# A change to a kernel

A Trainium2 kernel in raw Bass. Each change is traced through the code before it is run; then its result is given, and at the end why.

## The inputs

From the reference program:

~~~python
D_MODEL = 1024
BATCH = 1
SEQ = 1024
DEPTH = 1
DEC_BATCH = 1
DEC_SEQ = 32
PAST_LEN = 256
CHUNK = 64
D_SSM = D_MODEL // 2
SSM_GROUP_DIM = 16
SSM_GROUPS = D_SSM // SSM_GROUP_DIM
SSM_STATE = 64
D_POOL = D_MODEL // 2
POOL_WINDOWS = (2, 4, 8, 16)
POOL_GROUPS = len(POOL_WINDOWS)
POOL_GROUP_DIM = D_POOL // POOL_GROUPS
POOL_OUT_DIM = D_MODEL // POOL_GROUPS
POOL_MAXW = max(POOL_WINDOWS)
POOL_HIST = POOL_MAXW - 1
D_FF = 2816
D_IN_PROJ = D_SSM + D_POOL + 2 * D_MODEL
EPS = 1e-6
DT_MIN = 1e-3
DT_MAX = 1e-1
kernel_name = "gated_s5_pool_macaron_stream_step"
~~~

The reference program's inputs, by name, type and shape:

~~~text
x_prompt: float32 [1, 1024, 1024]
x_sample: float32 [1, 32, 1024]
state_ssm_re: float32 [1, 1, 32, 64]
state_ssm_im: float32 [1, 1, 32, 64]
cache_pool: float32 [1, 1, 15, 512]
ffn1_pre_g: float32 [1, 1024]
ffn1_w_in: float32 [1, 1024, 5632]
ffn1_w_out: float32 [1, 2816, 1024]
ffn1_post_g: float32 [1, 1024]
mix_pre_g: float32 [1, 1024]
w_in: float32 [1, 1024, 3072]
b_in: float32 [1, 3072]
ssm_lambda_re: float32 [1, 32, 64]
ssm_lambda_im: float32 [1, 32, 64]
ssm_log_step: float32 [1, 32]
ssm_b_re: float32 [1, 32, 64, 16]
ssm_b_im: float32 [1, 32, 64, 16]
ssm_c_re: float32 [1, 32, 16, 64]
ssm_c_im: float32 [1, 32, 16, 64]
ssm_d: float32 [1, 512]
ssm_w_glu: float32 [1, 512, 2048]
ssm_b_glu: float32 [1, 2048]
pool_w: float32 [1, 4, 128, 256]
pool_scale: float32 [1, 1024]
w_out: float32 [1, 1024, 1024]
mix_post_g: float32 [1, 1024]
ffn2_pre_g: float32 [1, 1024]
ffn2_w_in: float32 [1, 1024, 5632]
ffn2_w_out: float32 [1, 2816, 1024]
ffn2_post_g: float32 [1, 1024]
~~~

## The kernel

This version passes the check below. Parts that the changes do not touch are left out, as marked.

~~~python
from contextlib import ExitStack
from math import pi, sqrt
import numpy as np
import concourse.bass as bass
from concourse import mybir
F32 = mybir.dt.float32
F32R = mybir.dt.float32r
I32 = mybir.dt.int32
ACT = mybir.ActivationFunctionType
ALU = mybir.AluOpType
ds = bass.ds
P = 128
D = 1024
DT = D // P
DFF = 2816
HT = DFF // P
SEQ, DEC = 1024, 32
L = 8
KP, KS = SEQ // L, DEC // L
K = KP + KS
T = L * K
NB = 3
BW = T // NB
G, GC, NS = 32, 16, 64
NPAIR = G // 2
DS = 512
HIST = 15
EPS = 1e-6
RAW_SLOTS, SPLIT_SLOTS = 3, 3
WU = D
V_PRE1, V_POST1, V_PREM, V_POSTM, V_PRE2, V_POST2, V_PSC, V_BIN, V_BGLU, V_D = 0, 8, 16, 24, 32, 40, 48, 56, 80, 96
# ... lines 32 to 36 left out
def of(f, x):
    if not isinstance(x, Along):
        return f(x)
    v = [f(x.a * k + x.b) for k in range(x.n)]
    step = v[1] - v[0]
    assert all(q - p == step for p, q in zip(v, v[1:])), v
    return v[0] if step == 0 else x.i * step + v[0]
class Plan:
    def __init__(self):
        self.unit, self.block, self.last = {}, {}, []
        self.n = 0
    def add(self, key, units, blocks_of_unit, together=False):
        self.unit[key], self.block[key] = len(self.last), self.n
        for _ in range(units):
            self.n += 0 if together else blocks_of_unit
            self.last.append(self.n)
        if together:
            self.n += blocks_of_unit
            for u in range(units):
                self.last[-1 - u] = self.n
def groups(n):
    order = [("in", 0), ("in", 1)]
    for g in range(2, n):
        order += [("out", g - 2), ("in", g)]
# ... lines 61 to 71 stand in the diff
                plan.add(("fin", 3), 4, NB * DT, True)
            else:
                plan.add(("glu" if what == "in" else "merge", g), 2, *((NB,) if what == "in" else (NB * DT, True)))
# ... lines 75 to 83 left out
def layer(nc, a, outs):
    (y_prompt, y_sample, re_prompt, im_prompt, pool_prompt, re_sample, im_sample, pool_sample) = outs
    ctx = ExitStack()
    with ctx:
        def sb(name, shape, dt=F32, on=ctx):
            return on.enter_context(nc.sbuf_tensor(name, shape, dt))
        def sem(name):
            return ctx.enter_context(nc.semaphore(name))
# ... lines 92 to 94 left out
        u_dram = scratch("u_dram", (4, P, T))
        gate_dram = scratch("gate_dram", (2 * DT, P, T))
# ... lines 97 to 102 left out
        rstd = sb("rstd", [P, T])
        ident = sb("ident", [P, P])
        ones = sb("ones", [P, P])
        vecs = sb("vecs", [P, P])
# ... lines 107 to 115 left out
        z_hi = sb("z_hi", [P, DT, T], F32R)
        z_lo = sb("z_lo", [P, DT, T], F32R)
# ... lines 118 to 129 left out
        with ExitStack() as s:
            srow = sb("srow", [P, P], F32, s)
            crow = sb("crow", [P, 2, 4, 2, NS], F32, s)
            lsrow = sb("lsrow", [P, 2], F32, s)
            sp_ = sb("sp_", [P, 80], F32, s)
# ... lines 135 to 140 left out
            cc = sb("cc", [P, 2, NPAIR, GC], F32, s)
# ... lines 142 to 147 left out
            hrow = sb("hrow", [16, DS], F32, s)
            hcol = sb("hcol", [P, 4, 16], F32, s)
# ... lines 150 to 161 left out
            bst = sb("bst", [P, 6], F32, s)
# ... lines 163 to 171 left out
            up = sb("up", [P, 4 * T], F32, s)
# ... lines 173 to 175 left out
        mt = [ta[:, 0, :], ta[:, 1, :], tb[:, 0, :]]
        og = [tb[:, 1, :], std[:, :], rpost[:, :]]
        prow = mtmp[0:16].rearrange("p a b c -> p (a b c)")[:, 0:2 * DS].rearrange("p (w d) -> p w d", w=2)
        bank = [ctx.enter_context(nc.psum_tensor(f"bank{i}", [P, 512], F32)) for i in range(8)]
        PA, PB, PC = bank[0:3], bank[3:6], bank[6:8]
        w_loaded = [sem(f"w_loaded{i}") for i in range(RAW_SLOTS)]
        glu_value_loaded = sem("glu_value_loaded")
        w_hi_done, w_ready, pe_block = sem("w_hi_done"), sem("w_ready"), sem("pe_block")
        const_ready, vec_loaded = sem("const_ready"), sem("vec_loaded")
        vec_mm, vec_ready = sem("vec_mm"), sem("vec_ready")
        x_loaded = [sem(f"x_loaded{i}") for i in range(9)]
        x_turned, x_dve, x_act = sem("x_turned"), sem("x_dve"), sem("x_act")
        sq_done, sum_done, stat_done, std_done, recip_done = (sem(n) for n in ("sq_done", "sum_done", "stat_done", "std_done", "recip_done"))
        zhi_done, z_ready, h_done, t_done = sem("zhi_done"), sem("z_ready"), sem("h_done"), sem("t_done")
        acc_zero, acc_done = sem("acc_zero"), sem("acc_done")
        in_free, ta_done, silu_done, h_mul, hid_hi_done, hid_ready, out_free = (
# ... lines 192 to 197 stand in the diff
        m_stored = [sem(f"m_stored{b}") for b in range(NB)]
        pq_ready, prep_mm, prep_ev = sem("pq_ready"), sem("prep_mm"), sem("prep_ev")
        taps_stored, toep_loaded, ur_loaded = sem("taps_stored"), sem("toep_loaded"), sem("ur_loaded")
        e_mm, e_read, hb_ready, y_mm, y_ev, gelu_in, sig_done, y_full, y_stored = (
            sem(n) for n in ("e_mm", "e_read", "hb_ready", "y_mm", "y_ev", "gelu_in", "sig_done", "y_full", "y_stored"))
        y_loaded = [sem(f"y_loaded{j}") for j in range(4)]
        y_hi_done, y_ready, pooled, pl_hi_done, pl_ready = sem("y_hi_done"), sem("y_ready"), sem("pooled"), sem("pl_hi_done"), sem("pl_ready")
        hist_mm, hist_ev, tail_ready, last_mm, last_ev = sem("hist_mm"), sem("hist_ev"), sem("tail_ready"), sem("last_mm"), sem("last_ev")
        gp_loaded = [sem(f"gp_loaded{i}") for i in range(2)]
        gp_stored = [sem(f"gp_stored{i}") for i in range(2)]
# ... lines 208 to 213 left out
        block = ctx.enter_context(nc.Block())
        cols = lambda b: slice(b * BW, (b + 1) * BW)
        def fin_group(ph):
            return (MG if ph == 3 else FG) - 2
        def unit_source(key, g, q):
            if isinstance(key, tuple) and key[0] in (1, 2):
                f, what = key
                if what == "in":
                    c = of(lambda x: (2 * x + q // 2) * P + (q % 2) * DFF, g)
                    return a[f"ffn{f}_w_in"].rearrange("(k p) n -> p k n", p=P)[:, :, ds(c, P)], "k"
                return a[f"ffn{f}_w_out"][ds(of(lambda x: (2 * x + q) * P, g), P), :], None
# ... lines 225 to 232 stand in the diff
            if key == "glu":
                c = (2 * g + q) * P
                return a["ssm_w_glu"].rearrange("(k p) (h n) -> p k h n", p=P, h=2)[:, :, :, c:c + P], "kh"
# ... lines 236 to 245 stand in the diff
                dst = dst.rearrange("p (k n) -> p k n", k=DT)
            elif form == "g":
                dst = dst.rearrange("p (g o) -> p g o", g=4)
            elif form == "kh":
                dst = dst.rearrange("p (k h n) -> p k h n", k=4, h=2)
                sp.dma_start(dst[:, :, 0, :], src[:, :, 0, :]).then_inc(glu_value_loaded, 16)
                sp.wait_ge(glu_value_loaded, 16 * (2 * g + q + 1))
                sp.dma_start(dst[:, :, 1, :], src[:, :, 1, :]).then_inc(w_loaded[slot], 16)
                return
            sp.dma_start(dst, src).then_inc(w_loaded[slot], 16)
# ... lines 256 to 258 left out
        def split_place(u):
# ... lines 260 to 263 left out
            slot = of(lambda x: x % SPLIT_SLOTS, u)
            free = of(lambda x: plan.last[x - SPLIT_SLOTS], u) if isinstance(u, Along) or u >= SPLIT_SLOTS else 0
            return w_hi[:, slot, :], w_lo[:, slot, :], raw, free
        def split_hi(act, u):
            hi, _, raw, free = split_place(u)
            act.wait_ge(w_loaded[of(lambda x: x % RAW_SLOTS, u)], of(loaded_value, u))
            if isinstance(u, Along) or u >= SPLIT_SLOTS:
                act.wait_ge(pe_block, free)
            nc.scalar.activation(hi, raw, ACT.Copy).then_inc(w_hi_done, 1)
        def split_lo(dve, u):
            hi, lo, raw, _ = split_place(u)
            dve.wait_ge(w_hi_done, of(lambda x: x + 1, u))
            nc.vector.tensor_tensor(lo, raw, hi.bitcast(F32), ALU.subtract).then_inc(w_ready, 1)
        def three(out, lhs, rhs, first, last):
            (lh, ll), (rh, rl) = lhs, rhs
            nc.tensor.matmul(out, lh, rh, start=first, stop=False)
            nc.tensor.matmul(out, lh, rl, start=False, stop=False)
            return nc.tensor.matmul(out, ll, rh, start=False, stop=last)
        def wslices(slot, lo, hi):
            return w_hi[:, slot, lo:hi], w_lo[:, slot, lo:hi]
        def job(stage, kind, b):
            return {0: 0, 1: 3, 2: 9, 3: 15}[stage] + (3 if kind == "h" and stage else 0) + b
# ... lines 286 to 299 left out
        def stat(pe, J, out, free=None):
# ... lines 301 to 303 left out
            nc.tensor.matmul(out[:, 0:BW], ones[:, :], ssum[:, J % 2, :], start=True, stop=True).then_inc(stat_done, 1)
        def root(act, J, src):
            act.wait_ge(stat_done, J + 1)
            if J:
                act.wait_ge(recip_done, J)
            nc.scalar.activation(std[:, :], src[:, 0:BW], ACT.Sqrt, bias=epsc[:, 0:1], scale=1.0 / D).then_inc(std_done, 1)
# ... lines 310 to 315 stand in the diff
                act.wait_ge(h_done, 24 * (stage - 1) + 8 * b + m + 1)
            nc.scalar.activation(z_hi[:, m, cols(b)], xres[:, m, cols(b)], ACT.Copy,
                                 scale=vecs[:, gain + m:gain + m + 1]).then_inc(zhi_done, 1)
        def z_lo_part(dve, stage, b, m, gain):
            dve.wait_ge(zhi_done, 24 * stage + 8 * b + m + 1)
            nc.vector.scalar_tensor_tensor(z_lo[:, m, cols(b)], xres[:, m, cols(b)], vecs[:, gain + m:gain + m + 1],
                                           z_hi[:, m, cols(b)].bitcast(F32), ALU.mult, ALU.subtract).then_inc(z_ready, 1)
# ... lines 323 to 375 left out
        def dve_out(dve, ph, g, b, m, bank=None):
# ... lines 377 to 385 left out
        FIN_ROUND, FIN_BEFORE = [PB[0], PB[1], PB[2], PC[0]], [3, 5, 7, 0]
# ... lines 387 to 423 left out
        def stat_fin(pe, ph):
            stat(pe, job(stage_of(ph), "acc", 2), STAT_ACC[2], (out_free[ph], 24 * fin_group(ph) + 26 + 24))
# ... lines 426 to 430 left out
            def take(steps, n):
                for _ in range(n):
                    for what in [next(steps, None)]:
                        if what:
                            residual_step(dve, st, b_of[0], *what)
# ... lines 436 to 458 left out
        def act_last(act, ph, next_units):
# ... lines 460 to 492 left out
                sqh(1, m)
            if st == 1:
# ... lines 495 to 508 stand in the diff
                    add_squares(pool, job(st, "h", b))
        def stats_h(pe, stage, b):
            J = job(stage, "h", b)
            stat(pe, J, STAT_H[b], (std_done, J - 1) if b == 2 else None)
        def pe_in(pe, f, g, hooks=None):
# ... lines 514 to 517 left out
            for q, b in turns:
                u = of(lambda x: plan.unit[(f, "in", x)] + q, g)
                slot = of(lambda x: (plan.unit[(f, "in", x)] + q) % SPLIT_SLOTS, g)
# ... lines 521 to 552 left out
        def dve_ffn_in(dve, f, g, before=None):
# ... lines 554 to 607 left out
        def dve_ffn(dve, f, before, next_units):
            dve_ffn_in(dve, f, 0, before)
            dve_ffn_in(dve, f, 1)
            dve.wait_ge(acc_zero, 1 if f == 1 else 3)
            dve.sem_inc(out_free[f], 26)
            with dve.Fori(0, 4) as i:
                g = Along(i, 4, 2, 0)
                dve_outs(dve, f, g)
                dve_ffn_in(dve, f, g + 2)
                dve_outs(dve, f, g + 1)
                dve_ffn_in(dve, f, g + 3)
            dve_outs(dve, f, 8)
            dve_ffn_in(dve, f, 10)
            dve_last(dve, f, next_units)
        def act_ffn(act, f, next_units):
            st = 0 if f == 1 else 2
            act_ffn_in(act, f, 0, True, lambda b: root(act, job(st, "h", b), STAT_H[b]))
            act_ffn_in(act, f, 1, True)
            with act.Fori(0, 4) as i:
                g = Along(i, 4, 2, 0)
                act_outs(act, f, g)
                act_ffn_in(act, f, g + 2)
                act_outs(act, f, g + 1)
                act_ffn_in(act, f, g + 3)
            act_outs(act, f, 8)
            act_ffn_in(act, f, 10)
            act_last(act, f, next_units)
        def sp_ffn(sp, f, skip=0):
# ... lines 636 to 678 left out
        def pe_start(pe):
# ... lines 680 to 682 left out
            F = 0
            for tile in ORDER:
                rows = DEC if tile == 8 else P
                pe.wait_ge(x_loaded[tile], 16)
                for half in range(2):
                    if F >= 6:
                        pe.wait_ge(x_dve if F % 2 == 0 else x_act, (F - 6) // 2 + 1)
                    for j in range(4):
                        m = 4 * half + j
                        mm = nc.tensor.transpose(bank[F % 6][:, j * P:j * P + rows], xrow[0:rows, tile, m * P:(m + 1) * P],
# ... lines 693 to 695 left out
        def empty_x(eng, copy, which, done):
            F = 0
            for tile in ORDER:
                for half in range(2):
                    if F % 2 == which:
                        eng.wait_ge(x_turned, F + 1)
                        src = bank[F % 6][:, :].rearrange("p (j t) -> p j t", j=4)
                        dst = xres[:, 4 * half:4 * half + 4, :]
                        if tile < 8:
                            copy(dst[:, :, tile * K:tile * K + KP], src[:, :, 0:P]).then_inc(done, 1)
                        else:
                            for j in range(4):
                                ins = copy(dst[:, j, :].rearrange("p (s k) -> p s k", s=L)[:, :, KP:K],
                                           src[:, j, 0:DEC].rearrange("p (k s) -> p s k", s=L))
                            ins.then_inc(done, 1)
# ... lines 711 to 723 stand in the diff
            for c, n in enumerate(("ssm_c_re", "ssm_c_im")):
# ... lines 725 to 743 stand in the diff
            def __init__(self, eng, s, i=None, per=0, base=0):
                self.eng, self.s, self.i, self.per, self.base, self.n = eng, s, i, per, base, 0
            def do(self, ins):
                self.n += 1
                ins.then_inc(self.s, 1)
            def sync(self):
                if self.base + self.n > 0 or self.i is not None:
                    v = self.base + self.n
                    self.eng.wait_ge(self.s, v if self.i is None else self.i * self.per + v)
        def take(dst, src):
            return nc.vector.tensor_scalar(dst, src, 1.0, None, ALU.mult)
        def cmul(st, out, x, y, tmp, conj_x=False, neg_im=False):
# ... lines 756 to 771 left out
        def chain_exp(st, out, x):
            ts, stt = nc.vector.tensor_scalar, nc.vector.scalar_tensor_tensor
# ... lines 774 to 780 left out
            for c in (1 / 720, 1 / 120, 1 / 24, 1 / 6, 0.5, 1.0):
                st.sync(); st.do(stt(v("p"), v("p"), c, v("x"), ALU.add, ALU.mult))
# ... lines 783 to 804 stand in the diff
            for c in (6.28125, 0.00193500518798828125, 3.0199159819567e-7):
                st.sync(); st.do(stt(v("r"), v("n"), -c, x, ALU.mult, ALU.add))
                x = v("r")
# ... lines 808 to 813 stand in the diff
            st.sync()
# ... lines 815 to 822 left out
        def act_prep(act):
            act.wait_ge(prep_dve, 2)
            nc.scalar.activation(v("sn"), v("r"), ACT.Sin).then_inc(prep_act, 1)
# ... lines 826 to 831 stand in the diff
            st.sync()
# ... lines 833 to 898 left out
        def mix_unit(i, q):
# ... lines 900 to 926 stand in the diff
            for c in range(2):
                for p in range(4):
                    mm = nc.tensor.transpose(PB[c][:, p * P:(p + 1) * P], pt[:, c, p].rearrange("p s c -> p (s c)"), ident[:, :])
                mm.then_inc(prep_mm, 1)
            for p in range(4):
                for c in range(2):
                    mm = nc.tensor.matmul(PB[2][32 * p:32 * p + 32, 0:P], bbst[:, c, p].rearrange("p g c -> p (g c)"),
                                          qt[:, c, p, 0:L, :].rearrange("p k c -> p (k c)"), start=(c == 0), stop=(c == 1))
            mm.then_inc(prep_mm, 1)
        def pe_states(pe, i, hf):
            if hf == 0:
                pe.wait_ge(prep_ev, i * 3 + 3)
                pe.wait_ge(ur_loaded, (i + 1) * 128)
            else:
                pe.wait_ge(e_read, i * 2 + 2)
            for c in range(2):
                for qq in range(2):
                    for h in range(2):
                        p = 2 * hf + qq
                        mm = nc.tensor.matmul(PB[c][64 * h:64 * h + 64, qq * K:(qq + 1) * K], bint[:, c, p, 64 * h:64 * h + 64],
                                              ur[:, 2 * p + h, :], start=True, stop=True)
            mm.then_inc(e_mm, 1)
        def pe_y(pe, i, hf):
            if hf == 0:
                pe.wait_ge(toep_loaded, (i + 1) * 128)
            pe.wait_ge(hb_ready, i * 2 + (hf + 1))
            pe.wait_ge(y_ev, i * 2 + (hf + 1))
            for qq in range(2):
                p = 2 * hf + qq
                out = [PC[h][:, qq * K:(qq + 1) * K] for h in range(2)]
                for h in range(2):
                    nc.tensor.matmul(out[h], toep[:, 2 * p + h, :], ur[:, 2 * p + h, :], start=True, stop=False)
                for h in range(2):
                    rows = slice(64 * h, 64 * h + 64)
                    for c in range(2):
                        mm = nc.tensor.matmul(out[h], qt[rows, c, p, 1:L + 1, :].rearrange("p k c -> p (k c)"),
# ... lines 963 to 972 stand in the diff
            pre.do(nc.vector.memset(taps[:, 0:P], 0.0))
            pre.do(nc.vector.memset(hb[:, :, :, 0:1], 0.0))
            pre.sync()
            with dve.Fori(0, 4) as i:
                st = Steps(dve, own["dve_mix"], i, DVE_PER, 2)
# ... lines 978 to 987 stand in the diff
                tmp = lambda k: [mtmp[:, c, :, 0:k * GC].rearrange("p j (k c) -> p j k c", c=GC) for c in range(2)]
                per_k = lambda tab, c, k: pairs(tab, c).unsqueeze(3).broadcast_to(shp(k))
                per_c = lambda tab, c, k: pairs(tab, c).unsqueeze(2).broadcast_to(shp(k))
                cmul(st, (pt[:, 0], pt[:, 1]), [per_k(arev, c, L) for c in range(2)], [per_c(bb, c, L) for c in range(2)], tmp(L))
# ... lines 992 to 998 stand in the diff
                     tmp(L + 1), neg_im=True)
# ... lines 1000 to 1002 left out
                for c in range(2):
                    for h in range(2):
                        rows = slice(64 * h, 64 * h + 64)
# ... lines 1006 to 1022 left out
                st.do(cp(wt[:, :, :, KP:K], wt[:, :, :, 0:KS]))
                st.do(tt(dec[:, :, :], sm[:, S["m8"], ds(i * 4, 4)].unsqueeze(2).broadcast_to([P, 4, K]),
# ... lines 1025 to 1040 stand in the diff
            dve.wait_ge(e_mm, i * 2 + (hf + 1))
            E = [PB[c][:, 0:2 * K].rearrange("p (q k) -> p q k", k=K) for c in range(2)]
            w = [wt[:, c, 2 * hf:2 * hf + 2, :] for c in range(2)]
# ... lines 1044 to 1047 left out
            dve.wait_ge(e_read, i * 2 + (hf + 2))
# ... lines 1049 to 1063 left out
            for c in range(2):
                st.do(take(hfin[:, c, ds(i * 4 + 2 * hf, 2)].unsqueeze(2), hb[:, c, :, KP:KP + 1]))
                st.do(take(hfin[:, 2 + c, ds(i * 4 + 2 * hf, 2)].unsqueeze(2), hb[:, c, :, K:K + 1]))
            st.sync()
            for c in range(2):
# ... lines 1069 to 1076 stand in the diff
                qq, h = j // 2, j % 2
                g = 4 * hf + j
                ins = stt(yv[:, j, :], ur[:, g, :], dst_[:, g:g + 1], PC[h][:, qq * K:(qq + 1) * K], ALU.mult, ALU.add)
# ... lines 1080 to 1085 stand in the diff
            st.sync()
            st.do(nc.vector.tensor_scalar(ya[:, :, :], ya[:, :, :], 0.044715, 1.0, ALU.mult, ALU.add))
            st.sync()
            tt(ya[:, :, :], ya[:, :, :], yv[:, :, :], ALU.mult).then_inc(gelu_in, 1)
            dve.wait_ge(sig_done, i * 2 + (hf + 1))
# ... lines 1091 to 1130 stand in the diff
            def store_y(i, hf):
                sp.wait_ge(y_full, i * 2 + (hf + 1))
                for t in range(L):
                    sp.dma_start(y_dram.rearrange("(g c) t k -> c g t k", c=GC)[:, ds(i * 8 + 4 * hf, 4), t, :],
# ... lines 1135 to 1141 stand in the diff
                    sp.dma_start(ur[GC * s:GC * s + GC, :, :],
                                 u_dram.rearrange("j (g c) (s k) -> j s c g k", c=GC, s=L)[ds(i, 1), s]
# ... lines 1144 to 1147 left out
                for s in range(L):
                    sp.dma_start(toep[GC * s:GC * s + GC, :, :],
                                 taps_dram.rearrange("(g c) x -> c g x", c=GC)[:, :, P - GC * s:2 * P - GC * s]).then_inc(toep_loaded, 16)
            for q in range(3, 6):
                load_unit(sp, "mix", 0, q)
            with sp.Fori(0, 3) as j:
                load_unit(sp, "mix", Along(j, 3, 1, 1), 0)
                side(j)
                for q in range(1, 6):
# ... lines 1157 to 1166 stand in the diff
            st = Steps(pool, own["pool_prep"])
# ... lines 1168 to 1174 stand in the diff
                st.sync()
                st.do(nc.gpsimd.memset(ext[:, :, 0:2], 0.0))
# ... lines 1177 to 1181 left out
                src, dst = ext, sum_a
                for level in range(g + 1):
# ... lines 1184 to 1189 left out
                    src, dst = dst, src
# ... lines 1191 to 1257 left out
        def sp_after(sp):
            load_unit(sp, "glu", 0, 1)
            sp.wait_ge(pe_block, MIX_END)
            sp.wait_ge(y_stored, 128 * 9)
            for j in range(4):
# ... lines 1263 to 1269 stand in the diff
                        sp.wait_ge(gp_done, NB * (m - 1))
                    sp.dma_start(gp_in[:, m % 2, :], gate_dram[DT + m]).then_inc(gp_loaded[m % 2], 16)
# ... lines 1272 to 1385 left out
        def pe_end(pe):
            F = 0
# ... lines 1388 to 1406 left out
        def act_end(act):
            F = 0
            for tile in TILES:
                rows = DEC if tile == 8 else P
# ... lines 1411 to 1417 left out
        def sp_end(sp):
            yp = y_prompt.rearrange("(k s) d -> s k d", s=L)
            for tile in TILES:
                sp.wait_ge(yrow_ready, 2 * tile + 2)
                if tile == 8:
                    sp.dma_start(y_sample, yrow[0:DEC, 0, :]).then_inc(y_out[0], 16)
                else:
# ... lines 1425 to 1442 stand in the diff
            sp_ffn(sp, 2)
            sp_end(sp)
        @block.gpsimd
        def _(pool):
            nc.gpsimd.memset(ident[:, :], 0.0).then_inc(const_ready, 1)
            nc.gpsimd.memset(ones[:, :], 1.0).then_inc(const_ready, 1)
            nc.gpsimd.memset(epsc[:, :], EPS).then_inc(const_ready, 1)
            pool.wait_ge(const_ready, 3)
# ... lines 1451 to 1468 left out
        def _(act):
            split_hi(act, 0)
            split_hi(act, 1)
            act.wait_ge(const_ready, 5)
# ... lines 1473 to 1475 left out
            act.wait_ge(x_act, 9)
            for b in range(NB):
# ... lines 1478 to 1484 stand in the diff
            act_merge(act, [FIRST_F2, FIRST_F2 + 1])
            act_ffn(act, 2, [])
            act_end(act)
        @block.vector
        def _(dve):
            dve.wait_ge(vec_mm, 1)
            nc.vector.tensor_copy(vecs[:, :], PC[0][:, 0:P]).then_inc(vec_ready, 1)
# ... lines 1492 to 1497 left out
            dve.sem_inc(in_free[1], 3)
            for b in range(NB):
# ... lines 1500 to 1514 stand in the diff
            dve_end(dve)
        @block.tensor
# ... lines 1517 to 1525 stand in the diff
            pe_ffn(pe, 2)
            pe_end(pe)
# ... lines 1528 to 1560 left out
~~~

## The check

Each version is built for the chip and then run in the instruction-level simulator with its race detector on. The run must end, and the outputs must be finite and agree with the reference within bounds. A version can fail by a data race, a semaphore race, a deadlock, NaN or inf, wrong values, a read of memory that it has not written, or a refusal by the build. The simulator fills memory that was never written with NaN and refuses most reads of bytes that still belong to an earlier tile.

## Change 1, to the kernel above

~~~diff
--- before.py
+++ after.py
@@ -61,11 +61,17 @@
     return order + [("fin", n - 2)]
 FG = HT // 2
 MG = DT // 2
+PRE, MQ = 3, 5
+PASS = MQ * NB
 plan = Plan()
 for f in (1, 2):
     if f == 2:
+        plan.add("pre", PRE, NB)
+        plan.last[-PRE:] = [plan.n - PRE + 1 + u for u in range(PRE)]
         for t in range(4):
-            plan.add(("mix", t), 6, NB)
+            plan.add(("mix", t), MQ, NB)
+            plan.last.append(plan.n)
+        plan.add("post", 1, NB)
         plan.add("pool", 1, NB * DT)
         for what, g in groups(MG):
             if what == "fin":
@@ -192,6 +198,8 @@
             {f: sem(f"{n}{f}") for f in (1, 2, 3)} for n in ("in_free", "ta_done", "silu_done", "h_mul", "hid_hi_done", "hid_ready", "out_free"))
         h_spilled, h_back = sem("h_spilled"), sem("h_back")
         own = {n: sem(f"{n}_step") for n in ("dve_prep", "dve_mix", "dve_pool", "act_prep", "pool_prep")}
+        pre_scaled, pre_gate, pre_stored = sem("pre_scaled"), sem("pre_gate"), [sem(f"pre_stored{n}") for n in range(3)]
+        row_loaded = sem("row_loaded")
         sp_loaded, sp_mm, sp_ev = sem("sp_loaded"), sem("sp_mm"), sem("sp_ev")
         prep_act, prep_dve = sem("prep_act"), sem("prep_dve")
         m_scaled, m_out = sem("m_scaled"), sem("m_out")
@@ -225,8 +233,9 @@
             if key == "fin":
                 t = 2 * (fin_group(g)) + q
                 return (a["w_out"] if g == 3 else a[f"ffn{g}_w_out"])[t * P:(t + 1) * P, :], None
-            if key == "mix":
-                c = of(lambda x: (x * P, 4 * P + x * P)[q] if q < 2 else 8 * P + (4 * x + q - 2) * P, g)
+            if key in ("mix", "pre", "post"):
+                c = {"pre": (8 + q) * P, "post": (8 + 2 * DT - 1) * P}.get(key) or of(
+                    lambda x: (x * P, 4 * P + x * P)[q] if q < 2 else (8 + PRE + 3 * x + q - 2) * P, g)
                 return a["w_in"].rearrange("(k p) n -> p k n", p=P)[:, :, ds(c, P)], "k"
             if key == "pool":
                 return a["pool_w"].rearrange("g c o -> c g o"), "g"
@@ -236,10 +245,13 @@
             return a["w_out"][(2 * g + q) * P:(2 * g + q + 1) * P, :], None
         def load_unit(sp, key, g, q):
             name = key if isinstance(key, tuple) else (key,)
-            u_of = lambda x: plan.unit[(*name, x) if key != "pool" else "pool"] + q
+            u_of = lambda x: plan.unit[key if key in ("pool", "pre", "post") else (*name, x)] + q
             slot = of(lambda x: u_of(x) % RAW_SLOTS, g)
             if isinstance(g, Along) or u_of(g) >= RAW_SLOTS:
                 sp.wait_ge(w_ready, of(lambda x: u_of(x) - RAW_SLOTS + 1, g))
+            if key == "mix" and q == MQ:
+                sp.sem_inc(w_loaded[slot], 16)
+                return
             src, form = unit_source(key, g, q)
             dst = w_raw[:, slot, :]
             if form == "k":
@@ -310,6 +322,9 @@
         def recip(dve, J, dst):
             dve.wait_ge(std_done, J + 1)
             nc.vector.reciprocal(dst, std[:, :]).then_inc(recip_done, 1)
+        def recip_row(dve, stage, b):
+            recip(dve, job(stage, "h", b), rstd[:, cols(b)])
+            dve.wait_ge(recip_done, job(stage, "h", b) + 1)
         STAT_H = [PC[0], PC[1], PC[0]]
         def z_hi_part(act, stage, b, m, gain):
             if stage:
@@ -495,14 +510,11 @@
                 root(act, job(st, "h", 0), STAT_H[0])
             for m in range(DT):
                 sqh(2, m)
-            if st == 1:
-                root(act, job(st, "h", 1), STAT_H[1])
-                root(act, job(st, "h", 2), STAT_H[2])
         def pool_stage(pool, st):
             for b in range(NB):
                 add_squares(pool, job(st, "acc", b))
             if st == 1:
-                pool.wait_ge(pe_block, plan.block[("mix", 0)])
+                pool.wait_ge(pe_block, plan.block["pre"])
                 nc.gpsimd.memset(hrow[:, :], 0.0).then_inc(const_ready, 1)
             if st < 3:
                 for b in range(NB):
@@ -711,13 +723,16 @@
                     F += 1
         S = {n: k for k, n in enumerate("dt mag th n r sn sh cs ar ai den rden nr fr fi t0 t1 p x w2r w2i w4r w4i w8r w8i m2 m4 m8 rhr rhi un lrdt e0 e1".split())}
         LRE, LIM, H0R, H0I, LST = range(0, 80, 16)
-        PREP_DMAS = 16 * 14
+        ROW_DMAS, PREP_DMAS = 16 * 6, 16 * 8
         def sp_prep(sp):
-            sp.wait_ge(pe_block, plan.block[("mix", 0)])
+            sp.wait_ge(pe_block, plan.block["pre"])
             rows = lambda n: a[n].rearrange("(j g) s -> j (g s)", g=2)
+            sp.dma_start(lsrow[LST:LST + 16, :], a["ssm_log_step"].rearrange("(j g) -> j g", g=2)).then_inc(row_loaded, 16)
             for r, n in ((LRE, "ssm_lambda_re"), (LIM, "ssm_lambda_im"), (H0R, "state_ssm_re"), (H0I, "state_ssm_im")):
-                sp.dma_start(srow[r:r + 16, :], rows(n)).then_inc(sp_loaded, 16)
-            sp.dma_start(lsrow[LST:LST + 16, :], a["ssm_log_step"].rearrange("(j g) -> j g", g=2)).then_inc(sp_loaded, 16)
+                sp.dma_start(srow[r:r + 16, :], rows(n)).then_inc(row_loaded, 16)
+            sp.wait_ge(const_ready, 6)
+            sp.dma_start(hrow[1:16, :], a["cache_pool"]).then_inc(row_loaded, 16)
+        def sp_prep_tables(sp):
             for c, n in enumerate(("ssm_b_re", "ssm_b_im")):
                 sp.dma_start(braw[:, c], a[n].rearrange("(j g) s c -> g s j c", g=2).rearrange("g s j c -> (g s) j c")
                              ).then_inc(sp_loaded, 16)
@@ -725,19 +740,23 @@
                 for twice in range(2):
                     sp.dma_start(crow[:, c, :, twice, :], a[n].rearrange("g c s -> (g c) s").rearrange("(t p) s -> p t s", p=P)
                                  ).then_inc(sp_loaded, 16)
-            sp.wait_ge(const_ready, 6)
-            sp.dma_start(hrow[1:16, :], a["cache_pool"]).then_inc(sp_loaded, 16)
             sp.dma_start(cnt[:, :, :], a["window_counts"]).then_inc(sp_loaded, 16)
             sp.dma_start(mask[:, :], a["scan_mask"]).then_inc(sp_loaded, 16)
+        PREP_PSUM = PC[1][:, BW:BW + 144]
         def pe_prep(pe):
+            pe.wait_ge(row_loaded, ROW_DMAS)
+            pe.wait_ge(prep_dve, 1)
+            pe.wait_ge(std_done, job(1, "h", 1) + 1)
+            nc.tensor.transpose(PREP_PSUM[:, 0:80], srow[0:80, :], ident[0:80, 0:80])
+            for g in range(4):
+                mm = nc.tensor.transpose(PREP_PSUM[:, 80 + 16 * g:96 + 16 * g], hrow[:, g * P:(g + 1) * P], ident[0:16, 0:16])
+            mm.then_inc(sp_mm, 1)
+        def pe_prep_c(pe):
             pe.wait_ge(sp_loaded, PREP_DMAS)
-            pe.wait_ge(prep_dve, 1)
-            nc.tensor.transpose(PB[0][:, 0:80], srow[0:80, :], ident[0:80, 0:80])
-            for g in range(4):
-                nc.tensor.transpose(PB[0][:, P + 16 * g:P + 16 * g + 16], hrow[:, g * P:(g + 1) * P], ident[0:16, 0:16])
+            pe.wait_ge(pre_scaled, 8)
             for c in range(2):
                 for t in range(4):
-                    mm = nc.tensor.transpose(PB[1 + c][:, t * P:(t + 1) * P],
+                    mm = nc.tensor.transpose(PB[c][:, t * P:(t + 1) * P],
                                              crow[:, c, t].rearrange("p a s -> p (a s)"), ident[:, :])
             mm.then_inc(sp_mm, 1)
         class Steps:
@@ -783,22 +802,30 @@
             st.sync(); st.do(stt(out, v("p"), 1.0, smi[:, :].bitcast(F32), ALU.add, ALU.mult))
         def dve_prep_a(dve):
             ts, stt, tt, cp = nc.vector.tensor_scalar, nc.vector.scalar_tensor_tensor, nc.vector.tensor_tensor, nc.vector.tensor_copy
-            dve.wait_ge(sp_loaded, PREP_DMAS)
+            dve.wait_ge(row_loaded, ROW_DMAS)
             nc.vector.tensor_copy(srow[LST:LST + 16, :].rearrange("j (g s) -> j g s", g=2),
                                   lsrow[LST:LST + 16, :].unsqueeze(2).broadcast_to([16, 2, NS])).then_inc(prep_dve, 1)
+            recip_row(dve, 1, 0)
+            for r in range(3):
+                dve_pre_evac(dve, r)
+            recip_row(dve, 1, 1)
+            for r in range(3, 6):
+                dve_pre_evac(dve, r)
+            dve.sem_inc(m_scaled, 3)
             st = Steps(dve, own["dve_prep"])
             dve.wait_ge(sp_mm, 1)
-            st.do(cp(sp_[:, :], PB[0][:, 0:80]))
-            st.do(cp(hcol[:, :, :].rearrange("p g r -> p (g r)"), PB[0][:, P:P + 64]))
-            for c in range(2):
-                for h in range(2):
-                    half = slice(64 * h, 64 * h + 64)
-                    st.do(cp(cc[half, c], PB[1 + c][half, :].rearrange("p (j g c) -> p j g c", g=2, c=GC)[:, :, h, :]))
+            st.do(cp(sp_[:, :], PREP_PSUM[:, 0:80]))
+            st.do(cp(hcol[:, :, :].rearrange("p g r -> p (g r)"), PREP_PSUM[:, 80:144]))
             chain_exp(st, v("dt"), sp_[:, LST:LST + 16])
+            recip_row(dve, 1, 2)
+            dve_pre_evac(dve, 6)
+            split_lo(dve, plan.unit["pre"] + PRE)
             st.sync()
             st.do(tt(v("lrdt"), sp_[:, LRE:LRE + 16], v("dt"), ALU.mult))
             st.do(tt(v("th"), sp_[:, LIM:LIM + 16], v("dt"), ALU.mult))
             chain_exp(st, v("mag"), v("lrdt"))
+            dve_pre_evac(dve, 7)
+            split_lo(dve, plan.unit["pre"] + PRE + 1)
             st.sync(); st.do(ts(v("t0"), v("th"), 1 / (2 * pi), MAGIC, ALU.mult, ALU.add))
             st.sync(); st.do(ts(v("n"), v("t0"), MAGIC, None, ALU.subtract))
             x = v("th")
@@ -808,6 +835,7 @@
             st.sync(); st.do(ts(v("r"), v("r"), -3.1415925, 3.1415925, ALU.max, ALU.min))
             st.sync()
             dve.sem_inc(prep_dve, 1)
+            dve_pre_evac(dve, 8)
             return st
         def unit_modulus(st, re, im, t0, t1):
             tt = nc.vector.tensor_tensor
@@ -826,6 +854,11 @@
             nc.scalar.activation(v("sh"), v("r"), ACT.Sin, scale=0.5).then_inc(prep_act, 1)
         def dve_prep_b(dve, st):
             ts, stt, tt, cp = nc.vector.tensor_scalar, nc.vector.scalar_tensor_tensor, nc.vector.tensor_tensor, nc.vector.tensor_copy
+            dve.wait_ge(sp_mm, 2)
+            for c in range(2):
+                for h in range(2):
+                    half = slice(64 * h, 64 * h + 64)
+                    st.do(cp(cc[half, c], PB[c][half, :].rearrange("p (j g c) -> p j g c", g=2, c=GC)[:, :, h, :]))
             dve.wait_ge(prep_act, 2)
             st.do(tt(v("t0"), v("sh"), v("sh"), ALU.mult))
             st.sync(); st.do(ts(v("cs"), v("t0"), -2.0, 1.0, ALU.mult, ALU.add))
@@ -900,27 +933,88 @@
             return Along(i, 4, 6, plan.unit[("mix", 0)] + q)
         def mix_block(i, q, b):
             v0 = plan.block[("mix", 0)]
-            return i * 18 + (v0 + 3 * q + b + 1)
+            return i * PASS + (v0 + 3 * q + b + 1)
+        def skip_hi(act, i):
+            act.wait_ge(w_hi_done, i * 6 + (plan.unit[("mix", 0)] + MQ))
+            act.sem_inc(w_hi_done, 1)
+        def skip_lo(dve, i):
+            dve.wait_ge(w_ready, i * 6 + (plan.unit[("mix", 0)] + MQ))
+            dve.sem_inc(w_ready, 1)
+        PRE_BANK = [PB, PA, PB]
+        def pe_pre(pe):
+            u0 = plan.unit["pre"]
+            for b in range(NB):
+                for u in range(PRE):
+                    r = PRE * b + u
+                    if b == 0:
+                        pe.wait_ge(w_ready, u0 + u + 1)
+                        pe.wait_ge(out_free[1], 24 * fin_group(1) + 26 + 24)
+                    if u == 0:
+                        pe.wait_ge(z_ready, 24 + 8 * b + 8)
+                    if b == 2:
+                        pe.wait_ge(pre_scaled, u + 1)
+                    for k in range(DT):
+                        mm = three(PRE_BANK[b][u][:, 0:BW], wslices((u0 + u) % SPLIT_SLOTS, k * P, k * P + P),
+                                   (z_hi[:, k, cols(b)], z_lo[:, k, cols(b)]), k == 0, k == DT - 1)
+                    mm.then_inc(pe_block, 1)
+                    if r == 0:
+                        stat_fin(pe, 1)
+                    if r in (3, 5, 7):
+                        stats_h(pe, 1, (r - 3) // 2)
+                    if r == 6:
+                        pe_prep(pe)
+            pe_prep_c(pe)
+        def dve_pre_evac(dve, r):
+            b, u = divmod(r, PRE)
+            dve.wait_ge(pe_block, plan.block["pre"] + r + 1)
+            if r >= 3:
+                dve.wait_ge(pre_stored[r % 3], 16 * (r // 3))
+            nc.vector.tensor_tensor(mt[r % 3], PRE_BANK[b][u][:, 0:BW], rstd[:, cols(b)], ALU.mult).then_inc(pre_scaled, 1)
+        def act_pre(act):
+            def gate(r):
+                b, u = divmod(r, PRE)
+                act.wait_ge(pre_scaled, r + 1)
+                nc.scalar.activation(mt[r % 3], mt[r % 3], ACT.Sigmoid, bias=vecs[:, V_BIN + 8 + u:V_BIN + 9 + u]).then_inc(pre_gate, 1)
+                act.wait_ge(pre_gate, r + 1)
+                act.dma_start(gate_dram[u, :, cols(b)], mt[r % 3]).then_inc(pre_stored[r % 3], 16)
+            root(act, job(1, "h", 1), STAT_H[1])
+            for r in range(3):
+                gate(r)
+            root(act, job(1, "h", 2), STAT_H[2])
+            for r in range(3, 7):
+                gate(r)
+            split_hi(act, plan.unit["pre"] + PRE)
+            gate(7)
+            split_hi(act, plan.unit["pre"] + PRE + 1)
+            gate(8)
         def pe_mix(pe):
-            for b in range(NB):
-                stats_h(pe, 1, b)
-            pe.wait_ge(z_ready, 48)
             with pe.Fori(0, 4) as i:
-                for q in range(6):
+                for q in range(MQ):
                     pe.wait_ge(w_ready, i * 6 + (plan.unit[("mix", 0)] + q + 1))
                     slot = (plan.unit[("mix", 0)] + q) % SPLIT_SLOTS
                     for b in range(NB):
-                        pe.wait_ge(m_scaled, i * 18 + (3 * q + b + 1))
+                        pe.wait_ge(m_scaled, i * PASS + (3 * q + b + 1))
                         for k in range(DT):
                             mm = three(PA[b][:, 0:BW], wslices(slot, k * P, k * P + P),
                                        (z_hi[:, k, cols(b)], z_lo[:, k, cols(b)]), k == 0, k == DT - 1)
                         mm.then_inc(pe_block, 1)
                     if q == 1:
                         pe_tables(pe, i)
-                    if q in (2, 4):
-                        pe_states(pe, i, q // 2 - 1)
-                    if q in (3, 5):
-                        pe_y(pe, i, q // 2 - 1)
+                    if q == 2:
+                        pe_states(pe, i, 0)
+                    if q == 3:
+                        pe_y(pe, i, 0)
+                        pe_states(pe, i, 1)
+                    if q == 4:
+                        pe_y(pe, i, 1)
+            u = plan.unit["post"]
+            pe.wait_ge(w_ready, u + 1)
+            for b in range(NB):
+                pe.wait_ge(m_scaled, 4 * PASS + b + 1)
+                for k in range(DT):
+                    mm = three(PA[b][:, 0:BW], wslices(u % SPLIT_SLOTS, k * P, k * P + P),
+                               (z_hi[:, k, cols(b)], z_lo[:, k, cols(b)]), k == 0, k == DT - 1)
+                mm.then_inc(pe_block, 1)
         def pe_tables(pe, i):
             pe.wait_ge(pq_ready, i + 1)
             pe.wait_ge(e_read, i * 2 + 1)
@@ -963,10 +1057,14 @@
                                               hb[rows, c, qq, 0:K], start=False, stop=(c == 1))
             mm.then_inc(y_mm, 1)
         DVE_PER = 82
+        def dve_mix_evac(dve, i, q):
+            for b in range(NB):
+                dve.wait_ge(pe_block, mix_block(i, q, b))
+                dve.wait_ge(m_out, i * PASS + (3 * q + b + 1))
+                nc.vector.tensor_tensor(mt[b], PA[b][:, 0:BW], rstd[:, cols(b)], ALU.mult).then_inc(m_scaled, 1)
         def dve_mix(dve):
             tt, stt, cp = nc.vector.tensor_tensor, nc.vector.scalar_tensor_tensor, nc.vector.tensor_copy
             dve.wait_ge(h_spilled, 48)
-            dve.sem_inc(m_scaled, 3)
             dve.sem_inc(e_read, 1)
             dve.sem_inc(y_ev, 1)
             pre = Steps(dve, own["dve_mix"])
@@ -978,10 +1076,7 @@
                 st.sync()
                 pairs = lambda tab, c: tab[:, c, ds(i * 4, 4)]
                 def evac(q):
-                    for b in range(NB):
-                        dve.wait_ge(pe_block, mix_block(i, q, b))
-                        dve.wait_ge(m_out, i * 18 + (3 * q + b + 1))
-                        tt(mt[b], PA[b][:, 0:BW], rstd[:, cols(b)], ALU.mult).then_inc(m_scaled, 1)
+                    dve_mix_evac(dve, i, q)
                 split_lo(dve, mix_unit(i, 2))
                 dve.wait_ge(y_mm, i * 2 + 1)
                 shp = lambda k: [P, 4, k, GC]
@@ -992,7 +1087,7 @@
                 st.do(take(dst_[:, :], vecs[:, ds(i * 8 + V_D, 8)]))
                 st.do(take(bst[:, 0:1], vecs[:, ds(i * 1 + V_BIN, 1)]))
                 st.do(take(bst[:, 1:2], vecs[:, ds(i * 1 + (V_BIN + 4), 1)]))
-                st.do(take(bst[:, 2:6], vecs[:, ds(i * 4 + (V_BIN + 8), 4)]))
+                st.do(take(bst[:, 2:5], vecs[:, ds(i * 3 + (V_BIN + 8 + PRE), 3)]))
                 st.sync()
                 evac(0)
                 cmul(st, (qt[:, 0], qt[:, 1]), [per_k(apw, c, L + 1) for c in range(2)], [per_c(cc, c, L + 1) for c in range(2)],
@@ -1025,16 +1120,17 @@
                          mask[:, :].unsqueeze(1).broadcast_to([P, 4, K]), ALU.mult))
                 st.sync()
                 evac(2)
-                split_lo(dve, mix_unit(i, 5))
                 dve_states(dve, st, i, 0)
                 evac(3)
+                skip_lo(dve, i)
                 split_lo(dve, mix_unit(i, 6))
-                dve_y(dve, st, i, 0)
+                dve_y_sum(dve, st, i, 0)
+                dve_states(dve, st, i, 1)
+                dve_gelu(dve, st, i, 0)
                 evac(4)
                 split_lo(dve, mix_unit(i, 7))
-                dve_states(dve, st, i, 1)
-                evac(5)
-                dve_y(dve, st, i, 1)
+                dve_y_sum(dve, st, i, 1)
+                dve_gelu(dve, st, i, 1)
                 assert st.n == DVE_PER, st.n
         def dve_states(dve, st, i, hf):
             tt, stt, cp = nc.vector.tensor_tensor, nc.vector.scalar_tensor_tensor, nc.vector.tensor_copy
@@ -1069,8 +1165,8 @@
                 st.do(take(hb[:, c, :, KP:KP + 1], sp_[:, ds(i * 4 + (2 * hf + (H0R, H0I)[c]), 2)].unsqueeze(2)))
             st.sync()
             dve.sem_inc(hb_ready, 1)
-        def dve_y(dve, st, i, hf):
-            tt, stt = nc.vector.tensor_tensor, nc.vector.scalar_tensor_tensor
+        def dve_y_sum(dve, st, i, hf):
+            stt = nc.vector.scalar_tensor_tensor
             dve.wait_ge(y_mm, i * 2 + (hf + 2))
             dve.wait_ge(y_stored, i * 256 + 128 * (hf + 1))
             for j in range(4):
@@ -1080,6 +1176,8 @@
                 if j < 3:
                     st.do(ins)
             ins.then_inc(y_ev, 1)
+        def dve_gelu(dve, st, i, hf):
+            tt = nc.vector.tensor_tensor
             dve.wait_ge(y_ev, i * 2 + (hf + 2))
             st.sync()
             st.do(tt(ya[:, :, :], yv[:, :, :], yv[:, :, :], ALU.mult))
@@ -1091,40 +1189,48 @@
             tt(yv[:, :, :], yv[:, :, :], ya[:, :, :], ALU.mult).then_inc(y_full, 1)
         def act_mix(act):
             act.wait_ge(h_spilled, 48)
+            for n in range(3):
+                act.wait_ge(pre_stored[n], 48)
             act.sem_inc(m_out, 3)
             for b in range(NB):
                 act.sem_inc(m_stored[b], 16)
+            def evac(i, q, bias=None):
+                for b in range(NB):
+                    act.wait_ge(m_scaled, i * PASS + (3 * q + b + 1 + 3))
+                    fn = ACT.Identity if q < 2 and bias is None else ACT.Sigmoid
+                    if q == 1:
+                        nc.scalar.activation(up[:, ds(i * T + b * BW, BW)], mt[b], fn, bias=bst[:, 1:2]).then_inc(m_out, 1)
+                        continue
+                    act.wait_ge(m_stored[b], i * 64 + 16 * (max(q - 1, 0) + 1))
+                    nc.scalar.activation(og[b], mt[b], fn, bias=bst[:, q:q + 1] if bias is None else bias).then_inc(m_out, 1)
+                if q == 1:
+                    return
+                for b in range(NB):
+                    act.wait_ge(m_out, i * PASS + (3 * q + b + 1 + 3))
+                    if bias is not None:
+                        dst = gate_dram[2 * DT - 1, :, cols(b)]
+                    elif q == 0:
+                        dst = u_dram[ds(i, 1), :, cols(b)].rearrange("o p t -> p (o t)")
+                    else:
+                        dst = gate_dram[ds(i * 3 + (PRE + q - 2), 1), :, cols(b)].rearrange("o p t -> p (o t)")
+                    act.dma_start(dst, og[b]).then_inc(m_stored[b], 16)
             with act.Fori(0, 4) as i:
-                def evac(q):
-                    for b in range(NB):
-                        act.wait_ge(m_scaled, i * 18 + (3 * q + b + 1 + 3))
-                        fn = ACT.Sigmoid if q > 1 else ACT.Identity
-                        if q == 1:
-                            nc.scalar.activation(up[:, ds(i * T + b * BW, BW)], mt[b], fn, bias=bst[:, 1:2]).then_inc(m_out, 1)
-                            continue
-                        n = (0, None, 1, 2, 3, 4)[q]
-                        act.wait_ge(m_stored[b], i * 80 + 16 * (n + 1))
-                        nc.scalar.activation(og[b], mt[b], fn, bias=bst[:, q:q + 1]).then_inc(m_out, 1)
-                    for b in range(NB):
-                        if q == 1:
-                            continue
-                        act.wait_ge(m_out, i * 18 + (3 * q + b + 1 + 3))
-                        if q == 0:
-                            act.dma_start(u_dram[ds(i, 1), :, cols(b)].rearrange("o p t -> p (o t)"), og[b]).then_inc(m_stored[b], 16)
-                        else:
-                            act.dma_start(gate_dram[ds(i * 4 + q - 2, 1), :, cols(b)].rearrange("o p t -> p (o t)"),
-                                          og[b]).then_inc(m_stored[b], 16)
                 def gelu(hf):
                     act.wait_ge(gelu_in, i * 2 + (hf + 1))
                     nc.scalar.activation(ya[:, :, :], ya[:, :, :], ACT.Sigmoid, scale=2 * sqrt(2 / pi)).then_inc(sig_done, 1)
-                for q in range(6):
-                    if q < 4:
+                for q in range(MQ):
+                    if q < 3:
                         split_hi(act, mix_unit(i, q + 2))
-                    evac(q)
-                    if q in (3, 4):
-                        split_hi(act, mix_unit(i, q + 3))
-                    if q in (3, 5):
-                        gelu(q // 2 - 1)
+                    evac(i, q)
+                    if q == 3:
+                        skip_hi(act, i)
+                        split_hi(act, mix_unit(i, 6))
+                        gelu(0)
+                    if q == 4:
+                        split_hi(act, mix_unit(i, 7))
+                        gelu(1)
+            split_hi(act, plan.unit["post"] + 2)
+            evac(4, 0, vecs[:, V_BIN + 23:V_BIN + 24])
         def sp_mix(sp):
             sp.wait_ge(h_spilled, 48)
             sp.sem_inc(y_stored, 128)
@@ -1135,7 +1241,7 @@
                                  yv[GC * t:GC * t + GC, :, :]).then_inc(y_stored, 16)
             def side(i):
                 for b in range(NB):
-                    sp.wait_ge(m_stored[b], i * 80 + 32)
+                    sp.wait_ge(m_stored[b], i * 64 + 32)
                 sp.wait_ge(y_mm, i * 2 + 1)
                 sp.wait_ge(y_ev, i * 2 + 1)
                 for s in range(L):
@@ -1157,10 +1263,11 @@
                     load_unit(sp, "mix", Along(j, 3, 1, 1), q)
                     if q in (3, 4):
                         store_y(j, q - 3)
+            load_unit(sp, "post", 0, 0)
             side(3)
             load_unit(sp, "pool", 0, 0)
+            load_unit(sp, "glu", 0, 0)
             store_y(3, 0)
-            load_unit(sp, "glu", 0, 0)
             store_y(3, 1)
         def pool_windows(pool):
             pool.wait_ge(h_spilled, 48)
@@ -1168,7 +1275,7 @@
             tt, cp, ts = nc.gpsimd.tensor_tensor, nc.gpsimd.tensor_copy, nc.gpsimd.tensor_scalar
             for g in range(4):
                 w = 2 << g
-                pool.wait_ge(m_out, 18 * g + 6 + 3)
+                pool.wait_ge(m_out, PASS * g + 6 + 3)
                 if g == 0:
                     pool.wait_ge(own["dve_prep"], 2)
                 u = up[:, g * T:(g + 1) * T].rearrange("p (s k) -> p s k", s=L)
@@ -1263,7 +1370,7 @@
                 sp.dma_start(y_lo[:, j].bitcast(F32), y_dram[j * P:(j + 1) * P].rearrange("p t k -> p (t k)")).then_inc(y_loaded[j], 16)
             sp.wait_ge(tail_ready, 1)
             for b in range(NB):
-                sp.wait_ge(m_stored[b], 16 * 21)
+                sp.wait_ge(m_stored[b], 16 * 18)
             for m in range(DT + 1):
                 if m < DT:
                     if m >= 2:
@@ -1425,18 +1532,21 @@
                     sp.dma_start(yp[tile], yrow[:, tile % 4, :]).then_inc(y_out[tile % 4], 16)
             for i, n in enumerate((3, 2, 2, 2)):
                 sp.wait_ge(y_out[i], 16 * n)
-        FIRST_MIX, FIRST_F2 = plan.unit[("mix", 0)], plan.unit[(2, "in", 0)]
+        FIRST_PRE, FIRST_F2 = plan.unit["pre"], plan.unit[(2, "in", 0)]
         @block.sync
         def _(sp):
             sp_start(sp)
             sp_ffn(sp, 1, skip=3)
-            for q in range(3):
-                load_unit(sp, "mix", 0, q)
+            for q in range(PRE):
+                load_unit(sp, "pre", 0, q)
             for b in range(NB):
                 sp.wait_ge(h_done, 8 * b + 8)
                 sp.dma_start(h_dram[:, :, cols(b)], xres[:, :, cols(b)]).then_inc(h_spilled, 16)
                 if b == 0:
                     sp_prep(sp)
+                    for q in range(3):
+                        load_unit(sp, "mix", 0, q)
+                    sp_prep_tables(sp)
             sp_mix(sp)
             sp_after(sp)
             sp_merge(sp)
@@ -1478,7 +1588,8 @@
                 for m in range(DT):
                     z_hi_part(act, 0, b, m, V_PRE1)
                     square(act, job(0, "x", b), m, xres[:, m, cols(b)])
-            act_ffn(act, 1, [FIRST_MIX, FIRST_MIX + 1])
+            act_ffn(act, 1, [FIRST_PRE + u for u in range(PRE)])
+            act_pre(act)
             act_prep(act)
             act_mix(act)
             act_after(act)
@@ -1500,15 +1611,12 @@
                 for m in range(DT):
                     z_lo_part(dve, 0, b, m, V_PRE1)
             before = lambda st: (lambda b: recip_row(dve, st, b))
-            def recip_row(dve, st, b):
-                recip(dve, job(st, "h", b), rstd[:, cols(b)])
-                dve.wait_ge(recip_done, job(st, "h", b) + 1)
-            dve_ffn(dve, 1, before(0), [FIRST_MIX, FIRST_MIX + 1])
+            dve_ffn(dve, 1, before(0), [FIRST_PRE + u for u in range(PRE)])
             steps = dve_prep_a(dve)
-            for b in range(NB):
-                recip_row(dve, 1, b)
             dve_prep_b(dve, steps)
             dve_mix(dve)
+            split_lo(dve, plan.unit["post"] + 2)
+            dve_mix_evac(dve, 4, 0)
             dve_after(dve)
             dve_merge(dve, [FIRST_F2, FIRST_F2 + 1])
             dve_ffn(dve, 2, before(2), [])
@@ -1517,9 +1625,8 @@
         def _(pe):
             pe_start(pe)
             pe_ffn(pe, 1)
-            stat_fin(pe, 1)
+            pe_pre(pe)
             pe.sem_inc(y_mm, 1)
-            pe_prep(pe)
             pe_mix(pe)
             pe_after(pe)
             pe_merge(pe)
~~~

### Trace

1. The hunks, in order.
- Plan: adds "pre" (3 units), makes "mix" 5 units plus one phantom `plan.last` entry, adds "post".
- Semaphores: `pre_scaled`, `pre_gate`, `pre_stored[3]`, `row_loaded`.
- `unit_source` and `load_unit`: new `w_in` columns; a phantom load that only raises `w_loaded`.
- `recip_row` moves up; `act_last` loses roots 1 and 2; pool and SP wait on `plan.block["pre"]`.
- Prep DMAs split into 6 row and 8 table DMAs; transposes move to `PREP_PSUM` (PC[1]) and PB[0:2].
- `dve_prep_a`/`dve_prep_b`: recips, nine evacuations and two splits interleaved; `cc` copies move later.
- `skip_hi`/`skip_lo`, `pe_pre`, `act_pre`, `pe_mix` with PASS=15, "post" tail.
- `dve_y` splits into sum and gelu, and states(1) moves between them.
- `act_mix`, `sp_mix`, pool windows and final counts follow the new numbers; the main blocks are rewired.

2. Unit numbers. FFN 1 has 44 in, 18 out and 4 fin units: 66. Pre is 66..68 (slots 0,1,2), mix starts at 69, pass t at 69+6t, phantom 74+6t, post 93, pool 94, glu 95. Pre runs b-major, so unit u last appears at block 6+u+1; `plan.n - PRE + 1 + u` gives 7, 8, 9 past the start. Is `of` linear for unit 71+6i? Its free value is last[68+6i]: pre+9, then the phantoms pre+24, +39, +54. Step 15, as required.

3. Phantom counts. `skip_hi` waits `w_hi_done` for 74+6i, exactly the real and phantom units before it, then adds one; `skip_lo` does likewise on `w_ready`. Unit 75's `split_lo` waits 76, so it needs that increment, and ACT gives it before `split_hi(act, mix_unit(i, 6))`. SP's phantom increment of `w_loaded[2]` follows a wait for unit 71's split, and the next slot-2 load (77) waits `w_ready` 75, past the phantom. No increment crosses a wait.

4. Columns and biases. Pre takes columns 8..10, mix 11+3x+(q-2) gives 11..22, post 23. `gate_dram` rows are 0..2, 3..14, 15. Biases are V_BIN+8+u, `V_BIN + 8 + PRE` plus 3i, and V_BIN+23=79. All 16 gates are covered once.

5. `m_stored`: start 16, four stores a pass (q=0,2,3,4) make 64, post 16: 16+256+16=288=16*18. ACT waits 64i+16, 32, 48, 64 for q=0,2,3,4, one store behind each. `side(i)` waits 64i+32, the u store. `m_out` and `m_scaled` start at 3 and step 15; pool's 15g+9 is the end of q=1. Post uses i=4: 61..63 on `m_scaled` for PE, already reached by 3+60.

6. `dve.sem_inc(m_scaled, 3)` is a sequencer instruction, so it may fire before evacuations 3..5 finish reading PA. Can PE then overwrite PA? `pe_prep_c` runs before `pe_mix` and has `pe.wait_ge(pre_scaled, 8)`, which means evacuations 0..7 completed. That also frees PB[0] and PB[1] for the C transposes. PB[2], read by evacuation 8, is next written in `pe_tables`, behind `pq_ready`, which comes later from DVE.

7. `mt` reuse. Evacuation r waits `pre_stored[r % 3]` at 16*(r//3); ACT's in-place sigmoid waits `pre_scaled`, and its DMA waits `pre_gate`, so the store is ordered after the activation. Before mix, ACT waits all three at 48 and only then raises `m_out`, which DVE's mix evacuations await. One DMA in flight per semaphore, so partial counts cannot mix.

8. PC[1] sharing: BW=352, 352+144=496 columns, within 512. PE's prep transposes come after `std_done` reaches 8, that is after root(h,1) has read PC[1]. By the Trainium skill's PSUM page the bank matters rather than the address, and ACT has left it. stats_h(2) goes to PC[0], so DVE's copies of `PREP_PSUM` meet no PE write. pe_y comes far later, behind `hb_ready`.

9. Chain through the pre phase. PE r=0..2 need three splits; r=3 needs `z_ready` 40; then stats_h(0). Could ACT's root(h,0) sit before those splits or z parts? In `act_last` only `sqh(2, m)` follows root(h,0), so any split or z part there precedes it. Next: recip(h,0) on DVE waits `row_loaded`=96, needing pool's memset, which waits `pe_block` at pre. Root(h,1) waits recip_done 7; r=6 waits `pre_scaled` 1; pe_prep then std_done 8; evacuations 3..5 need gates 0..2; r=7 then stats_h(2); root(h,2) waits recip_done 8, given by recip_row(1,1). The chain runs forward.

10. stat_fin now follows r=0, which waits `z_ready` 32. Whether z of b=0 precedes root(acc,2) on ACT and DVE, and which bank `STAT_ACC[2]` is, lies in lines left out. Nothing printed shows a cycle or a clash with PB/PA. The handling of three `next_units` is also left out.

11. Table data. `cnt`, `mask` and `braw` are no longer behind DVE's `sp_loaded` wait. DVE's `sp_mm` 2 follows PE's `sp_loaded` 128 (8 DMAs counted). Pool's `cnt` read waits `m_out` 9, reached only through DVE mix evacuations after `dve_prep_b`. `own["dve_prep"]` 2 still means `sp_` and `hcol`. The `cc` copies are covered by the following `st.sync()`.

12. Mix order. DVE: states(0), evac 3, y_sum(0), states(1), gelu(0), evac 4, y_sum(1). PE: states(0) after q2; y(0), states(1) after q3; y(1) after q4. pe_y(0) needs hb from states(0), given before evac 3. states(1) overwrites `hb` only after y_sum(0) waited `y_mm` 2i+2. PB is rewritten after `e_read` 2i+2. y_sum(1) overwrites `yv` after `y_stored` 256i+256; SP's store_y(i,0) needs `w_ready` 76+6i, given before y_sum(0). store_y(i,1) needs 77+6i, from the split after evac 4. In the last pass SP loads glu before store_y(3,0): it waits `w_ready` 93, phantom 92 counted before y_sum(0). Pool's load waits 92, and post's 91. All are met in time.

13. The tail: glu0's `split_hi` waits last[92], the end of mix pass 3; `split_lo` follows on DVE, then evacuation of post. PE's post waits `w_ready` 94, unit 93, split within pass 3. Sound.

14. Weighing: every printed count agrees. The riskiest new access is PE's reuse of PA and PB after the pre phase, closed by `pe.wait_ge(pre_scaled, 8)`. What remains is stat_fin's delayed place and `STAT_ACC[2]`, in unseen lines; a deadlock or bank race there would come first. The forecast is a pass.

Verdict before the run: it passes the check (chance of passing: 73 in 100).

### Result

The version passed the check.

## Why change 1 passed

A near version failed with a data race:

~~~text
PsumBankConflict: PSUM bank conflict (core 0): Activation READ(bank7) and the earlier PE WRITE(bank7) both use PSUM bank 7, partitions 0-31, and nothing orders them: the earlier instruction is PE instruction #5002 and engine Activation is only synchronized with PE instructions through #4977.
Prior Instruction I-9447 :  PE Matmult wait:S[prep_dve]>=1 out=[dt.float32@bank7_set+352:[[512, 128], [1, 80]]] in=[dt.float32@ident_set:[[128, 80], [1, 80]], dt.float32@srow_set:[[128, 80], [1, 128]]] start_tensor_calc=True stop_tensor_calc=True is_transpose=True tile_size=(128, 128) tile_position=(0, 0) 
[cut]
~~~

From that version to this one:

~~~diff
--- before.py
+++ after.py
@@ -747,4 +747,5 @@
             pe.wait_ge(row_loaded, ROW_DMAS)
             pe.wait_ge(prep_dve, 1)
+            pe.wait_ge(std_done, job(1, "h", 1) + 1)
             nc.tensor.transpose(PREP_PSUM[:, 0:80], srow[0:80, :], ident[0:80, 0:80])
             for g in range(4):
~~~

The tightest place is bank 7, which is `PC[1]`. `STAT_H[1]` puts the sum for the second block there, ACT's `root(act, job(1, "h", 1), STAT_H[1])` reads columns 0 to 351, and `PREP_PSUM` takes columns 352 to 495 of the same bank for PE's prep transposes. Disjoint columns do not help. The message charges one bank and one set of partitions, and the Trainium skill's PSUM page likewise says that a different address in the same bank and quadrant still collides.

The line that orders the pair is `pe.wait_ge(std_done, job(1, "h", 1) + 1)`. The job number is 7, so PE waits for `std_done` 8, which that root raises on completion.

The near version lacks only this line. Its message names a PE transpose of `srow` into bank 7 at column 352, shown with a wait on `prep_dve` alone, against an ACT read of bank 7. The read fits that root, and #4977 the stat matmul it waits for: between that matmul and the transpose PE issues only the 24 matmuls of block 6, so the transpose is the 25th after it, and 5002 less 4977 is 25. PE's wait for `pre_scaled` 1 before block 6 orders it behind the first evacuation on DVE, not behind that root.

The trace in hindsight. Step 8 decided it: it named `std_done` reaching 8, the 496 columns and the rule by bank, and the near version's message confirms the risk it closed. Step 14 ranked the reuse of PA and PB as riskiest, closed by `pre_scaled` 8; that wait is sound, but the two runs together isolate only the bank 7 pair.

Recounted: units 66, 69, 74, 93 and 95; `m_stored` 288; `row_loaded` 96; `sp_loaded` 128; `w_ready` 76, 77, 91, 92, 93 and 94.

Step 10 left open the place of `stat_fin`, the bank of `STAT_ACC[2]` and the handling of three `next_units`, all in left-out lines. The pass settles these for the simulator only; no chip run is shown.

To carry over. When a change places a new PE output in unused columns of a PSUM bank and quadrant that another engine still reads, check that PE waits on the completion of that read itself, or on something that comes only after that completion, because neither disjoint columns nor a wait on progress that does not itself follow the completion of the read order the pair.
